# A change to a kernel

A Trainium2 kernel in raw Bass. Each change is traced through the code before it is run; then its result is given, and at the end why.

## The inputs

From the reference program:

~~~python
D_MODEL = 1024
BATCH = 1
SEQ = 256
DEPTH = 1
DEC_BATCH = 8
DEC_SEQ = 8
PAST_LEN = 1024
PAGE_SIZE = 128
HEAD_DIM = 64
MIX_WIDTH = D_MODEL
SB_WIDTH = MIX_WIDTH // 2
DIFF_WIDTH = MIX_WIDTH - SB_WIDTH
SB_HEADS = SB_WIDTH // HEAD_DIM
DIFF_HEADS = DIFF_WIDTH // (2 * HEAD_DIM)
PROJ_WIDTH = 3 * SB_WIDTH + 3 * DIFF_WIDTH
N_EXPERTS = 32
TOP_K = 4
D_FF = D_MODEL
SWIGLU_LIMIT = 7.0
SWIGLU_ALPHA = 1.702
Q_BLOCK = 128
EXPERT_BLOCK = 128
LN_EPS = 1e-5
DEEPNORM_ALPHA = (2.0 * DEPTH) ** 0.25
DEEPNORM_BETA = (8.0 * DEPTH) ** -0.25
NEG_INF = -1e30
kernel_name = "hybrid_sb_diff_moe_deepnorm_step"
~~~

The reference program's inputs, by name, type and shape:

~~~text
x_prompt: float32 [1, 256, 1024]
x_sample: float32 [8, 8, 1024]
cache_sb_k: float32 [1, 80, 128, 8, 64]
cache_sb_v: float32 [1, 80, 128, 8, 64]
cache_diff_k: float32 [1, 80, 128, 4, 2, 64]
cache_diff_v: float32 [1, 80, 128, 4, 128]
page_table: int32 [8, 8]
w_in: float32 [1, 1024, 3072]
lambda_q1: float32 [1, 64]
lambda_k1: float32 [1, 64]
lambda_q2: float32 [1, 64]
lambda_k2: float32 [1, 64]
subln_g: float32 [1, 128]
w_out: float32 [1, 1024, 1024]
ln1_g: float32 [1, 1024]
ln1_b: float32 [1, 1024]
w_router: float32 [1, 1024, 32]
b_router: float32 [1, 32]
w_gate_up: float32 [1, 32, 1024, 2048]
b_gate_up: float32 [1, 32, 2048]
w_down: float32 [1, 32, 1024, 1024]
b_down: float32 [1, 32, 1024]
ln2_g: float32 [1, 1024]
ln2_b: float32 [1, 1024]
~~~

## The kernel

This version passes the check below. Parts that the changes do not touch are left out, as marked.

~~~python
from contextlib import ExitStack
import numpy as np
import concourse.bass as bass
from concourse import mybir
ALU = mybir.AluOpType
ACT = mybir.ActivationFunctionType
AX = mybir.AxisListType
F32 = mybir.dt.float32
I32 = mybir.dt.int32
U32 = mybir.dt.uint32
P = 128
D = 1024
KD = D // P
PROMPT, DEC_B, DEC_T = 256, 8, 8
SAMPLES = DEC_B * DEC_T
TOKENS = PROMPT + SAMPLES
# ... lines 17 to 19 left out
PAST, PAGE = 1024, 128
PAGES = PAST // PAGE
EXPERTS, TOP_K = 32, 4
# ... lines 23 to 26 left out
SLOT = 2048
RING = 12
SEED = 1
# ... lines 30 to 33 left out
Q_SCALE = HD ** -0.5
NEG = -1e30
SLOPES = [2.0 ** (-8.0 * (h + 1) / 4) for h in range(4)]
CONST = {}
# ... lines 38 to 44 left out
def constants():
    t = np.zeros((P, CONST_W), np.float32)
    def put(name, a):
        at, n = CONST[name]
        t[:, at:at + n] = a
    i, j = np.arange(P)[:, None], np.arange(P)[None, :]
    put("ident", i == j)
# ... lines 52 to 61 left out
    own = (n >= 0) & (n < 8)
# ... lines 63 to 67 left out
    put("half", i // 64)
    put("is_c0", c == 0)
    put("is_c1", c == 1)
# ... lines 71 to 87 stand in the diff
    def mark(self, ins, k=1):
        ins.then_inc(self.sem, k)
        self.n += k
        return self
    def link(self, ins):
        self.mark(ins)
        self.wait()
def decoder_step(nc, a, out, consts, scratch):
# ... lines 96 to 99 left out
    with ExitStack() as ctx:
        arena = ctx.enter_context(nc.sbuf_tensor("arena", [P, 52800], F32))
        small_i = ctx.enter_context(nc.sbuf_tensor("small_i", [P, 224], I32))
        psum = ctx.enter_context(nc.psum_tensor("psum", [P, 8, BANK], F32))
        top = [0]
        def sem(name):
            return ctx.enter_context(nc.semaphore(name))
        def room(n, at=None):
            start = top[0] if at is None else at
# ... lines 109 to 113 left out
        slot = [ring[:, s * SLOT:(s + 1) * SLOT] for s in range(RING)]
        tab = room(CONST_W)
        mixT = room(8 * TOKENS).rearrange("p (k t) -> p k t", k=8)
# ... lines 117 to 119 left out
        ident = const["ident"]
# ... lines 121 to 124 left out
        v_new = room(3 * D).rearrange("p (b d) -> p b d", b=3)
        qkT = room(4 * 4 * TOKENS).rearrange("p (n h t) -> p n h t", n=4, h=4)
        q_all = room(DEC_B * 2 * P).rearrange("p (b y r) -> p b y r", b=DEC_B, y=2)
# ... lines 128 to 139 left out
        act_done = sem("act_done")
        dve_done = sem("dve_done")
        pool_done = sem("pool_done")
# ... lines 143 to 149 stand in the diff
        act_own, dve_own = sem("act_own"), sem("dve_own")
        caches = [a[n][0].rearrange(r) for n, r in (
            ("cache_sb_k", "n s h d -> n s (h d)"), ("cache_diff_k", "n s h c d -> n s (h c d)"),
            ("cache_sb_v", "n s h d -> n s (h d)"), ("cache_diff_v", "n s h d -> n s (h d)"))]
# ... lines 154 to 168 stand in the diff
        def load_weights(sp, e, s):
            if s < KD:
                src = a["w_gate_up"][0, bass.ds(e, 1), s * P:(s + 1) * P, :].rearrange("e p n -> (e p) n")
                dst = slot[s]
            else:
                j = s - KD
                src = a["w_down"][0, bass.ds(e, 1), 2 * j * P:(2 * j + 2) * P, :].rearrange("e (r p) n -> p (e r) n", p=P)
                dst = slot[s].rearrange("p (r n) -> p r n", r=2)
            sp.dma_start(dst, src).then_inc(w_loaded[s], 16)
        def rev(t, n):
            return t[:, 0:n][:, ::-1]
        def proj_dst(b, n, rows):
            if n in (2, 5):
                return v_new[rows, b, (n // 3) * 512:(n // 3) * 512 + 512]
            i = {0: 0, 1: 1, 3: 2, 4: 3}[n]
            return qk_rows[rows, b, i * 512:i * 512 + 512]
        lam_in = room(4 * HD, at=proj_end)
        lam_tmp = room(4 * HD, at=proj_end + 4 * HD)
        with nc.Block() as block:
            @block.sync
            def _(sp):
                sp.dma_start(ident, consts[:, 0:P]).then_inc(ident_loaded, 16)
                for b in (2, 0, 1):
                    sp.dma_start(x_in[0:BLOCKS[b][1], b, :], x_dram[b]).then_inc(x_loaded[b], 16)
                for k in range(KD):
                    sp.dma_start(ring[:, k * PROJ:(k + 1) * PROJ], w_in[k * P:(k + 1) * P, :]).then_inc(w_sem[k], 16)
# ... lines 195 to 203 stand in the diff
                evac = {"act": Count(pe, act_done), "dve": Count(pe, dve_done)}
                pe.wait_ge(ident_loaded, 16)
                for n, b in enumerate((2, 0, 1)):
                    t0, nt = BLOCKS[b]
                    pe.wait_ge(x_loaded[b], 16)
                    for g in range(2):
                        if n:
                            evac["act" if g == 0 else "dve"].next()
                        for c in range(4):
                            k = 4 * g + c
                            ins = nc.tensor.transpose(psum[:, 6 + g, c * P:c * P + nt],
                                                      x_in[0:nt, b, k * P:(k + 1) * P], ident[0:nt, 0:nt])
                        done.mark(ins)
                evac["act"].next()
                evac["dve"].next()
# ... lines 219 to 257 left out
            def projection_copies(eng, me, own):
# ... lines 259 to 282 left out
                for n in range(12):
# ... lines 284 to 288 left out
                    src = psum[:, 6 + n % 2, :].rearrange("p (h t) -> p h t", h=4)[:, :, 0:nt]
                    scale = Q_SCALE if i % 2 == 0 else 1.0
                    if b == 2 and i % 2 == 0:
                        eng.wait_ge(pool_done, 1)
# ... lines 293 to 328 left out
        NK = PAST + SAMPLES
        NKP = PAST + P
        NCH = NKP // P
        top[0] = att_at
        kT = [room(4 * 512).rearrange("p (h k) -> p h k", h=4) for _ in range(2)]
        soft, stick, prob = room(NKP), room(NKP), room(NKP)
        wT = [room(NCH * P).rearrange("p (k r) -> p k r", k=NCH) for _ in range(2)]
        q_now = room(2 * P).rearrange("p (y r) -> p y r", y=2)
        o_rows = [room(P) for _ in range(2)]
        o_tmp = room(32).rearrange("p (h q) -> p h q", h=4)
        zeros = room(D)
        cols = room(64)
        one, neg_max, total, factor, coef, neg_lam, lam_e = (
            cols[:, 0:1], cols[:, 1:9], cols[:, 9:17], cols[:, 17:25], cols[:, 25:26], cols[:, 26:27], cols[:, 27:29])
        Z = [psum[:, 0:2, :].rearrange("p b c -> p (b c)"), psum[:, 2:4, :].rearrange("p b c -> p (b c)")]
        BY_KIND = (4, 7)
        ZN = [psum[:, n, 0:64] for n in BY_KIND]
        O = [psum[:, n, 128:256] for n in BY_KIND]
        OT = [psum[:, n, 256:384] for n in BY_KIND]
        copied = {"dve": sem("copied_dve"), "act": sem("copied_act")}
        scored = sem("scored")
        z_ready = [sem("z_sb_ready"), sem("z_diff_ready")]
        q_ready = sem("q_ready")
        log_ready = sem("log_ready")
        stick_ready = sem("stick_ready")
        w_ready = [sem("w_sb_ready"), sem("w_diff_ready")]
# ... lines 355 to 385 stand in the diff
                else:
                    nc.scalar.activation(dst, src, ACT.Copy).then_inc(copied["act"], 1)
            @block.sync
            def _(sp):
                for j in range(4):
                    sp.dma_start(slot[8 + j].rearrange("p (r n) -> p r n", r=2),
# ... lines 392 to 399 stand in the diff
            @block.gpsimd
            def _(pool):
                nc.gpsimd.memset(prob[:, NK:], 0.0).then_inc(pool_done, 1)
                nc.gpsimd.memset(zeros, 0.0).then_inc(pool_done, 1)
                pool.wait_ge(pool_done, 3)
                pool.dma_start(y_dram[EXPERTS * SLOTS:, :].rearrange("(i s) d -> s i d", s=SLOTS),
                               zeros[0:SLOTS, :].rearrange("p (o d) -> p o d", o=1).to_broadcast([SLOTS, MAX_EXTRA, D])
                               ).then_inc(rows_zeroed, 16)
                with pool.Fori(0, DEC_B) as b:
                    pool.wait_ge(z_ready[1], b + SEED)
                    nc.gpsimd.tensor_copy(q_now, q_all[:, bass.ds(b, 1), :, :].rearrange("p b y r -> p (b y) r")
                                          ).then_inc(q_ready, 1)
                pool.wait_ge(rows_zeroed, 16)
            @block.tensor
# ... lines 414 to 484 stand in the diff
                    width = 128 * (qb + 1)
                    if u >= 2:
                        pe.wait_ge(p_free, u - 1)
                    for h in range(nh):
                        hh, at = h0 + h, place(nh, h) * width
                        r = slice(64 * (hh % 2), 64 * (hh % 2) + 64)
                        ins = nc.tensor.matmul(ztile(u)[:, at:at + width],
                                               qkT[r, 2 * y, hh // 2, qb * P:(qb + 1) * P],
                                               qkT[r, 2 * y + 1, hh // 2, 0:width], start=True, stop=True)
                    ins.then_inc(p_scored, 1)
                turns = [0]
                def mix(u):
# ... lines 497 to 499 left out
                    for g in range(2 - y):
# ... lines 501 to 503 left out
                        for c in range(4):
                            ins = nc.tensor.transpose(psum[:, 5 + t % 2, c * P:(c + 1) * P],
                                                      (stick if y == 0 else prob)[:, (4 * g + c) * P:(4 * g + c + 1) * P],
                                                      ident)
# ... lines 508 to 515 left out
                    for h in range(n_out):
                        hh = h0 // (1 + y) + h
                        for kb in range(nkb):
                            if y == 0:
                                dst = psum[64 * (hh % 2):64 * (hh % 2) + 64, 4, (hh // 2) * P:(hh // 2 + 1) * P]
                                v = v_new[:, kb, hh * HD:(hh + 1) * HD]
                            else:
                                dst = psum[:, 7, hh * P:(hh + 1) * P]
                                v = v_new[:, kb, 512 + hh * P:512 + (hh + 1) * P]
                            ins = nc.tensor.matmul(dst, v, wT[y][:, (place(nh, h) if y == 0 else h) * nkb + kb, :],
                                                   start=(kb == 0), stop=(kb == nkb - 1))
                    ins.then_inc(p_mixed, 1)
# ... lines 528 to 536 stand in the diff
                    if u + 2 < 6:
                        score(u + 2)
            @block.scalar
            def _(act):
# ... lines 541 to 577 stand in the diff
                        act.wait_ge(p_scored, u + 1)
                        own.link(nc.scalar.activation(soft[:, 0:PAST], Z[u % 2], ACT.Abs))
                        own.link(nc.scalar.activation(soft[:, 0:PAST], soft[:, 0:PAST], ACT.Exp, scale=-1.0))
                        nc.scalar.activation(soft[:, 0:PAST], soft[:, 0:PAST], ACT.Ln, bias=1.0).then_inc(p_log, 1)
                        act.wait_ge(p_stick, u // 2 + 1)
                        nc.scalar.activation(stick[:, 0:PAST], stick[:, 0:PAST], ACT.Exp).then_inc(p_w[y], 1)
                    else:
                        act.wait_ge(p_max, u // 2 + 1)
                        for h in range(nh):
                            own.mark(nc.scalar.activation(prob[:, h * width:(h + 1) * width],
                                                          prob[:, h * width:(h + 1) * width], ACT.Exp,
                                                          bias=neg_max[:, h:h + 1], accum_out=total[:, h:h + 1]))
                        own.wait()
                        act.nop().then_inc(p_exp, 1)
# ... lines 592 to 598 stand in the diff
                dve.wait_ge(setup_done, 1)
                own.link(nc.vector.tensor_tensor(neg_lam, lam_e[:, 1:2], lam_e[:, 0:1], ALU.subtract))
                own.link(nc.vector.tensor_scalar(neg_lam, neg_lam, -LAM_INIT, None, ALU.add))
# ... lines 602 to 653 stand in the diff
                    y, qb, h0, nh = units[u]
                    dve.wait_ge(p_mixed, u + 1)
                    nc.vector.tensor_copy(mixT[:, 4 * y:4 * y + 4, qb * P:(qb + 1) * P],
                                          psum[:, 7 if y else 4, :].rearrange("p (h q) -> p h q", h=4)
                                          ).then_inc(p_stored, 1)
                for u, (y, qb, h0, nh) in enumerate(units):
# ... lines 660 to 662 left out
                    if y == 0:
                        over = lambda n: tile(n).rearrange("p (o k) -> p o k", o=1).to_broadcast([P, nh, width])
                        dve.wait_ge(p_log, u // 2 + 1)
                        own.link(nc.vector.scalar_tensor_tensor(out=soft[:, 0:PAST], in0=Z[u % 2], scalar=0.0,
                                                                in1=soft[:, 0:PAST], op0=ALU.max, op1=ALU.add))
                        own.link(nc.vector.tensor_tensor(heads(soft), heads(soft), over("pmask"), ALU.mult))
                        for h in range(nh):
                            seg = slice(h * width, (h + 1) * width)
                            own.mark(nc.vector.tensor_tensor_scan(
                                out=rev(stick[:, seg], width), data0=one.to_broadcast([P, width]),
                                data1=rev(soft[:, seg], width), initial=0.0, op0=ALU.mult, op1=ALU.add))
# ... lines 674 to 735 left out
        which = room(3 * 4).rearrange("p (b k) -> p b k", b=3)
# ... lines 737 to 769 left out
        def norm(dve, link, r, nt, n, dst, g, ready, loaded):
# ... lines 771 to 784 left out
            nc.vector.tensor_tensor(dst, r, ln_rows[0:nt, g + 1, :], ALU.add).then_inc(ready, 1)
        with nc.Block() as block:
            @block.sync
            def _(sp):
# ... lines 789 to 792 left out
                sp.dma_start(b_route, a["b_router"].to_broadcast([P, EXPERTS])).then_inc(c_loaded, 16)
                sp.dma_start(b_down[0:EXPERTS, :], a["b_down"][0]).then_inc(c_loaded, 16)
                for i, n in enumerate(("ln1_g", "ln1_b", "ln2_g", "ln2_b")):
                    sp.dma_start(ln_rows[:, i, :], a[n].to_broadcast([P, D])).then_inc(ln_loaded, 16)
# ... lines 797 to 805 left out
            def _(pe):
# ... lines 807 to 861 left out
                for i, b in enumerate((0, 1, 2)):
# ... lines 863 to 865 left out
                    for n in range(2):
                        bank = (4, 5, 6, 7, 4, 5)[2 * i + n]
# ... lines 868 to 871 left out
            def _(act):
# ... lines 873 to 875 left out
                for n in range(3):
                    w = min(BANK, 4 * TOKENS - n * BANK)
                    ins = nc.scalar.activation(r_norm[:, n * BANK:n * BANK + w], psum[:, n, 0:w], ACT.Sqrt,
                                               scale=1.0 / P, bias=norm_cols[:, 0:1])
                    ins.then_inc(root_ready, 1)
                pe_o.next()
                nc.scalar.activation(res[0:64, 0, 512:1024], psum[64:128, 3, :], ACT.Copy).then_inc(half_moved, 1)
# ... lines 883 to 909 left out
            def _(dve):
# ... lines 911 to 942 left out
                for n, b in enumerate(order):
# ... lines 944 to 957 left out
                    nc.vector.tensor_reduce(picked[0:nt, b, :], hot[0:nt, b, :, :].rearrange("p k e -> p e k"),
                                            AX.X, ALU.add).then_inc(picked_ready, 1)
# ... lines 960 to 978 left out
                sixties, item, at, first, tmp, tmp2 = work
# ... lines 980 to 985 left out
                link.link(nc.vector.tensor_tensor_scan(out=end, data0=one_col.to_broadcast([P, EXPERTS]),
                                                       data1=sixties[:, 3, :], initial=0.0, op0=ALU.mult, op1=ALU.add))
# ... lines 988 to 1019 left out
                for i, b in enumerate((0, 1, 2)):
# ... lines 1021 to 1023 left out
                    nc.vector.scalar_tensor_tensor(out=base[0:nt, b, :], in0=x1[0:nt, b, :], scalar=DEEP,
                                                   in1=psum[0:nt, k:k + 2, :].rearrange("p n c -> p (n c)"),
                                                   op0=ALU.mult, op1=ALU.add).then_inc(base_ready, 1)
                dve.wait_ge(table_loaded, 32)
                nc.vector.tensor_scalar(idx_all, idx_all, const["half"], None, ALU.add).then_inc(idx_ready, 1)
# ... lines 1029 to 1059 left out
        w_used = [sem(f"w_used{s}") for s in range(RING)]
# ... lines 1061 to 1069 left out
        with nc.Block() as block:
            @block.sync
            def _(sp):
                def load_bias(e):
                    sp.dma_start(bias_row[0:1, :], a["b_gate_up"][0, bass.ds(e, 1), :]).then_inc(bias_loaded, 16)
# ... lines 1075 to 1085 left out
                with sp.Fori(0, MAX_EXTRA) as j:
                    with sp.If(j < extras):
                        load_item(j + EXPERTS, sp.value_load(extra_dram[bass.ds(j, 1), 0:1], min_val=0,
                                                             max_val=EXPERTS - 1))
            @block.gpsimd
            def _(pool):
                def gather(t):
                    nc.gpsimd.tensor_copy(idx_now, idx_all[:, bass.ds(t, 1)]).then_inc(idx_copied, 1)
                    pool.wait_ge(idx_copied, t + 1)
                    pool.sem_inc(idx_seen, 1)
                    pool.indirect_dma_start(xg, None, x1_dram,
                                            bass.IndirectOffsetOnAxis(ap=idx_now, axis=0)).then_inc(gathered, 16)
# ... lines 1098 to 1103 left out
            def _(pe):
                def turn(t):
                    pe.wait_ge(gathered, 16 * t + 16)
                    for c in range(4):
                        ins = nc.tensor.transpose(psum[:, 2, c * P:(c + 1) * P], xg[:, c * P:(c + 1) * P], ident)
                    ins.then_inc(xg_turned, 1)
# ... lines 1110 to 1148 left out
            def _(act):
                act.sem_inc(y_stored, SEED)
                def body(t):
                    act.wait_ge(gate_clamped, t + 1)
                    nc.scalar.activation(sig, gate_in, ACT.Sigmoid, scale=SIG_ALPHA).then_inc(sig_ready, 1)
                    act.wait_ge(hid_turned, t + 1)
                    nc.scalar.activation(hidT, psum[:, 3, :], ACT.Copy).then_inc(hid_copied, 1)
                    act.wait_ge(w_used[RING - 1], t + 1)
                    act.wait_ge(y_stored, 32 * t + SEED)
                    nc.scalar.activation(y_rows, psum[:, 4, :], ACT.Copy).then_inc(y_copied, 1)
# ... lines 1159 to 1164 left out
            def _(dve):
# ... lines 1166 to 1170 left out
                def body(t):
# ... lines 1172 to 1176 left out
                    nc.vector.scalar_tensor_tensor(out=up_in, in0=up_in, scalar=1.0, in1=gate_in,
                                                   op0=ALU.add, op1=ALU.mult).then_inc(e_dve, 1)
                    dve.wait_ge(e_dve, 2 * t + 2)
                    dve.wait_ge(sig_ready, t + 1)
                    nc.vector.tensor_tensor(hid, up_in, sig, ALU.mult).then_inc(hid_ready, 1)
# ... lines 1182 to 1189 left out
        with nc.Block() as block:
            @block.gpsimd
            def _(pool):
                extras = pool.value_load(count_i[0:1, 0:1], min_val=0, max_val=MAX_EXTRA)
                pool.wait_ge(y_stored, 32 * extras + 32 * EXPERTS + SEED)
                pool.sem_inc(idx_seen, 1)
# ... lines 1196 to 1233 left out
def build(nc, inputs):
# ... lines 1235 to 1241 left out
    outs = [nc.dram_tensor(f"out_{i}", s, mybir.dt.from_np(np.dtype(t)), kind="ExternalOutput").ap()
# ... lines 1243 to 1246 left out
    for i, what in enumerate(("sb_k", "sb_v", "diff_k", "diff_v")):
        flat = "a b t h c d -> (a b t) (h c d)" if what == "diff_k" else "a b t h d -> (a b t) (h d)"
        rows = outs[2 + i].rearrange(flat)
# ... lines 1250 to 1265 left out
~~~

## The check

Each version is built for the chip and then run in the instruction-level simulator with its race detector on. The run must end, and the outputs must be finite and agree with the reference within bounds. A version can fail by a data race, a semaphore race, a deadlock, NaN or inf, wrong values, a read of memory that it has not written, or a refusal by the build. The simulator fills memory that was never written with NaN and refuses most reads of bytes that still belong to an earlier tile. The race detector takes semaphore waits and drains, with what follows from them, as order. Queue order serves between TensorE's matmuls and transposes, except in the row-tile case below; on another engine it does not order a compute instruction's write after an earlier compute instruction's read, whatever the distance. It also counts as data races, when nothing orders them, two engines on one PSUM bank and 32-partition quadrant, reads included; two matmuls from different row tiles of one tiling mode into one bank and quadrant; and two Pool instructions in which different Q7 cores both read or both write the same 16 partitions, the cores being counted from each operand's start partition. A wait on an engine's compute instruction covers its earlier compute instructions. Most reads of SBUF or PSUM bytes last written under another tensor's name are refused, padding included.

## Change 1, to the kernel above

~~~diff
--- before.py
+++ after.py
@@ -71,17 +71,17 @@
     put("row", i)
     return t
 class Count:
-    def __init__(self, eng, sem, per=None):
-        self.eng, self.sem, self.per, self.n, self.turn = eng, sem, per, 0, None
-    def enter(self, turn, per=None):
-        self.turn, self.per, self.first = turn, per if per is not None else self.per, self.n
+    def __init__(self, eng, sem):
+        self.eng, self.sem, self.n, self.turn = eng, sem, 0, None
+    def enter(self, turn, per, start=0):
+        self.turn, self.per, self.first, self.start = turn, per, self.n, start
     def leave(self, turns):
         assert self.n - self.first == self.per, (self.sem, self.n - self.first, self.per)
         self.n = self.first + self.per * turns
         self.turn = None
     def wait(self, back=0):
         v = self.n - back
-        self.eng.wait_ge(self.sem, v if self.turn is None else self.turn * self.per + v)
+        self.eng.wait_ge(self.sem, v if self.turn is None else self.turn * self.per + (v - self.start * self.per))
     def next(self, k=1):
         self.n += k
         self.wait()
@@ -143,7 +143,7 @@
         w_in_used = sem("w_in_used")
         rows_out = sem("rows_out")
         page_loaded = [sem(f"page_loaded{s}") for s in range(8)]
-        slot_used = [sem(f"slot_used{s}") for s in range(RING)]
+        slot_used = {s: sem(f"slot_used{s}") for s in range(4, 8)}
         w_loaded = [sem(f"w_loaded{s}") for s in range(RING)]
         w_out_loaded = sem("w_out_loaded")
         turned = sem("turned")
@@ -154,15 +154,17 @@
         TURNS = 22
         def past_used(sp, b, s):
             if s < 4:
-                sp.wait_ge(turned, TURNS * b + (4 * (s + 1) - TURNS))
+                sp.wait_ge(turned, TURNS * b + ((4, 8, 15, 19)[s] - TURNS))
             else:
                 sp.wait_ge(slot_used[s], b)
-        def load_pages(sp, b, s, reuse=False):
-            pages = [sp.value_load(a["page_table"][bass.ds(b, 1), 4 * (s % 2) + j:4 * (s % 2) + j + 1],
-                                   min_val=0, max_val=caches[0].shape[0] - 1) for j in range(4)]
+        def page_numbers(sp, b):
+            return nc.values_load_multi_w_load_instructions(
+                a["page_table"][bass.ds(b, 1), :], engines=[mybir.EngineType.SP], min_val=0,
+                max_val=caches[0].shape[0] - 1)[1]
+        def load_pages(sp, b, s, pages, reuse=False):
             if reuse:
                 past_used(sp, b, s)
-            for j, page in enumerate(pages):
+            for j, page in enumerate(pages[4 * (s % 2):4 * (s % 2) + 4]):
                 sp.dma_start(slot[s][:, j * 512:(j + 1) * 512],
                              caches[s // 2][bass.ds(page, 1), :, :].rearrange("n s d -> (n s) d")
                              ).then_inc(page_loaded[s], 16)
@@ -195,9 +197,10 @@
                 sp.dma_start(tab[:, P:], consts[:, P:]).then_inc(tab_loaded, 16)
                 for i, n in enumerate(("lambda_q1", "lambda_k1", "lambda_q2", "lambda_k2")):
                     sp.dma_start(lam_in[:, i * HD:(i + 1) * HD], a[n].to_broadcast([P, HD])).then_inc(lam_loaded, 16)
+                pages = page_numbers(sp, 0)
                 for s in range(8):
                     sp.wait_ge(w_in_used, ((s + 1) * SLOT - 1) // PROJ + 1)
-                    load_pages(sp, 0, s)
+                    load_pages(sp, 0, s, pages)
             @block.tensor
             def _(pe):
                 done = Count(pe, pe_done)
@@ -355,31 +358,33 @@
         max_ready = sem("max_ready")
         factor_ready = sem("factor_ready")
         mixed = [sem("mixed_sb"), sem("mixed_diff")]
-        o_copied = sem("o_copied")
+        o_copied = [sem("o_sb_copied"), sem("o_diff_copied")]
         o_turned = [sem("o_sb_turned"), sem("o_diff_turned")]
-        mix_stored = sem("mix_stored")
+        mix_stored = [sem("sb_stored"), sem("diff_stored")]
         setup_done, rows_zeroed = sem("setup_done"), sem("rows_zeroed")
         who = lambda j: "dve" if j % 2 == 0 else "act"
+        KEYS, WEIGHTS = (0, 11), (19, 8)
         units = [(0, 0, 0, 8), (1, 0, 0, 8), (0, 1, 0, 4), (1, 1, 0, 4), (0, 1, 4, 4), (1, 1, 4, 4)]
         def place(nh, h):
             return (h % 2) * (nh // 2) + h // 2
         p_scored, p_turned, p_copied = sem("prompt_scored"), sem("prompt_turned"), sem("prompt_copied")
         p_log, p_stick, p_w = sem("prompt_log"), sem("prompt_stick"), [sem("prompt_sb_weights"), sem("prompt_diff_weights")]
+        recip_done, first_half, reduced = sem("recip_done"), sem("first_half"), sem("reduced")
         p_exp, mix_part = sem("prompt_exp"), sem("mix_part")
         p_max, p_mixed, p_stored = sem("prompt_max"), sem("prompt_mixed"), sem("prompt_stored")
         p_free = sem("prompt_scores_used")
         with nc.Block() as block:
-            def copy_bank(eng, b, j):
-                eng.wait_ge(turned, b * TURNS + (j + 1))
+            def copy_bank(eng, turn, j):
+                eng.wait_ge(turned, turn * TURNS + (j + 1))
                 src = psum[:, 5 + j % 2, :]
-                if j < 16:
-                    y, pg = j // 8, j % 8
-                    eng.wait_ge(scored, 4 * b + (pg // 4 + 1) * y + SEED)
-                    dst, src = kT[pg // 4][:, :, (pg % 4) * P:(pg % 4 + 1) * P], src.rearrange("p (h k) -> p h k", h=4)
+                y, n = next((y, j - KEYS[y]) for y in (0, 1) if 0 <= j - KEYS[y] < PAGES or 0 <= j - WEIGHTS[y] < 3)
+                if 0 <= n < PAGES:
+                    eng.wait_ge(scored, 4 * turn + ((n // 4 + 1) * y + SEED))
+                    dst, src = kT[n // 4][:, :, (n % 4) * P:(n % 4 + 1) * P], src.rearrange("p (h k) -> p h k", h=4)
                 else:
-                    y, n = (j - 16) // 3, (j - 16) % 3
+                    n = j - WEIGHTS[y]
                     k0, k1 = 4 * n, min(4 * n + 4, NCH)
-                    eng.wait_ge(mixed[y], b + SEED)
+                    eng.wait_ge(mixed[y], turn + (SEED - y))
                     dst, src = wT[y][:, k0:k1, :], src.rearrange("p (k r) -> p k r", k=4)[:, 0:k1 - k0, :]
                 if who(j) == "dve":
                     nc.vector.tensor_copy(dst, src).then_inc(copied["dve"], 1)
@@ -392,8 +397,9 @@
                                  a["w_out"][0, 2 * j * P:(2 * j + 2) * P, :].rearrange("(r p) n -> p r n", p=P)
                                  ).then_inc(w_out_loaded, 16)
                 with sp.Fori(1, DEC_B) as b:
-                    for s in (0, 1, 2, 3, 4, 5, 6, 7):
-                        load_pages(sp, b, s, True)
+                    pages = page_numbers(sp, b)
+                    for s in range(8):
+                        load_pages(sp, b, s, pages, True)
                 for s in range(8):
                     past_used(sp, DEC_B, s)
                     load_weights(sp, 0, s)
@@ -414,71 +420,87 @@
             def _(pe):
                 for s in (*z_ready, scored, *mixed, *o_turned):
                     pe.sem_inc(s, SEED)
-                with pe.Fori(0, DEC_B) as b:
-                    ev = lambda j: (copied[who(j)], b * (TURNS // 2) + (j // 2 + 1 + SEED))
-                    def bank_free(j):
-                        if j >= 2:
-                            pe.wait_ge(*ev(j - 2))
-                        else:
-                            pe.wait_ge(copied[who(j)], b * (TURNS // 2) + SEED)
-                    for y in range(2):
-                        for pg in range(PAGES):
-                            j = 8 * y + pg
-                            s = 2 * y + pg // 4
-                            if pg % 4 == 0:
-                                pe.wait_ge(page_loaded[s], 64 * b + 64)
-                            bank_free(j)
-                            for h in range(4):
-                                at = (pg % 4) * 512 + h * P
-                                ins = nc.tensor.transpose(psum[:, 5 + j % 2, h * P:(h + 1) * P],
-                                                          slot[s][:, at:at + P], ident)
-                            ins.then_inc(turned, 1)
-                        if y == 0:
-                            pe.wait_ge(q_ready, b + 1)
-                            pe.wait_ge(stick_ready, 2 * b + SEED)
-                        else:
-                            pe.wait_ge(max_ready, b + SEED)
-                        for c in range(2):
-                            pe.wait_ge(*ev(8 * y + 4 * c + 2))
-                            pe.wait_ge(*ev(8 * y + 4 * c + 3))
-                            for h in range(4):
-                                ins = nc.tensor.matmul(Z[y][32 * h:32 * h + 32, c * 512:(c + 1) * 512],
-                                                       q_now[:, y, 32 * h:32 * h + 32], kT[c][:, h, :],
-                                                       start=True, stop=True)
-                            ins.then_inc(scored, 1)
-                        pe.wait_ge(mix_stored, 2 * b + SEED)
+                def bank_free(turn, j, first=False):
+                    if first and j in (11, 12):
+                        j -= 3
+                    if j >= 2:
+                        pe.wait_ge(copied[who(j)], turn * (TURNS // 2) + ((j - 2) // 2 + 1 + SEED))
+                    else:
+                        pe.wait_ge(copied[who(j)], turn * (TURNS // 2) + SEED)
+                def bank_copied(turn, j):
+                    pe.wait_ge(copied[who(j)], turn * (TURNS // 2) + (j // 2 + 1 + SEED))
+                def score_keys(b, y, first=False):
+                    for pg in range(PAGES):
+                        j = KEYS[y] + pg
+                        s = 2 * y + pg // 4
+                        if pg % 4 == 0:
+                            pe.wait_ge(page_loaded[s], 64 * b + 64)
+                        bank_free(b, j, first)
                         for h in range(4):
-                            ins = nc.tensor.matmul(ZN[y][32 * h:32 * h + 32, :], q_now[:, y, 32 * h:32 * h + 32],
-                                                   qkT[:, 2 * y + 1, h, 256:320], start=True, stop=True)
-                        ins.then_inc(z_ready[y], 1)
-                    for y in range(2):
-                        pe.wait_ge(w_ready[y], b + 1)
-                        for n in range(3):
-                            j = 16 + 3 * y + n
-                            bank_free(j)
-                            chunks = range(4 * n, min(4 * n + 4, NCH))
-                            for k in chunks:
-                                ins = nc.tensor.transpose(psum[:, 5 + j % 2, (k % 4) * P:(k % 4 + 1) * P],
-                                                          (stick if y == 0 else prob)[:, k * P:(k + 1) * P], ident)
-                            ins.then_inc(turned, 1)
-                        for k in range(NCH):
-                            if k % 4 == 0:
-                                pe.wait_ge(*ev(16 + 3 * y + k // 4))
-                                if k < 8:
-                                    pe.wait_ge(page_loaded[4 + 2 * y + k // 4], 64 * b + 64)
-                            for h in range(4):
-                                if k < 8:
-                                    v = slot[4 + 2 * y + k // 4][:, (k % 4) * 512 + h * P:(k % 4) * 512 + (h + 1) * P]
-                                else:
-                                    v = v_new[:, 2, y * 512 + h * P:y * 512 + (h + 1) * P]
-                                ins = nc.tensor.matmul(O[y][32 * h:32 * h + 32, :], wT[y][:, k, 32 * h:32 * h + 32],
-                                                       v, start=(k == 0), stop=(k == NCH - 1))
-                            if k in (3, 7):
-                                ins.then_inc(slot_used[4 + 2 * y + k // 4], 1)
-                        ins.then_inc(mixed[y], 1)
-                    for y in range(2):
-                        pe.wait_ge(o_copied, 2 * b + y + 1)
-                        nc.tensor.transpose(OT[y], o_rows[y], ident).then_inc(o_turned[y], 1)
+                            at = (pg % 4) * 512 + h * P
+                            ins = nc.tensor.transpose(psum[:, 5 + j % 2, h * P:(h + 1) * P],
+                                                      slot[s][:, at:at + P], ident)
+                        ins.then_inc(turned, 1)
+                    if y == 0:
+                        pe.wait_ge(q_ready, b + 1)
+                        pe.wait_ge(stick_ready, 2 * b + SEED)
+                    else:
+                        pe.wait_ge(max_ready, b + SEED)
+                    for c in range(2):
+                        bank_copied(b, KEYS[y] + 4 * c + 2)
+                        bank_copied(b, KEYS[y] + 4 * c + 3)
+                        for h in range(4):
+                            ins = nc.tensor.matmul(Z[y][32 * h:32 * h + 32, c * 512:(c + 1) * 512],
+                                                   q_now[:, y, 32 * h:32 * h + 32], kT[c][:, h, :],
+                                                   start=True, stop=True)
+                        ins.then_inc(scored, 1)
+                    pe.wait_ge(mix_stored[y], b + SEED)
+                    for h in range(4):
+                        ins = nc.tensor.matmul(ZN[y][32 * h:32 * h + 32, :], q_now[:, y, 32 * h:32 * h + 32],
+                                               qkT[:, 2 * y + 1, h, 256:320], start=True, stop=True)
+                    ins.then_inc(z_ready[y], 1)
+                def mix_values(b, y, turn):
+                    pe.wait_ge(w_ready[y], b + 1)
+                    for n in range(3):
+                        j = WEIGHTS[y] + n
+                        bank_free(turn, j)
+                        for k in range(4 * n, min(4 * n + 4, NCH)):
+                            ins = nc.tensor.transpose(psum[:, 5 + j % 2, (k % 4) * P:(k % 4 + 1) * P],
+                                                      (stick if y == 0 else prob)[:, k * P:(k + 1) * P], ident)
+                        ins.then_inc(turned, 1)
+                    for k in range(NCH):
+                        if k % 4 == 0:
+                            bank_copied(turn, WEIGHTS[y] + k // 4)
+                            if k < 8:
+                                pe.wait_ge(page_loaded[4 + 2 * y + k // 4], 64 * b + 64)
+                        for h in range(4):
+                            if k < 8:
+                                v = slot[4 + 2 * y + k // 4][:, (k % 4) * 512 + h * P:(k % 4) * 512 + (h + 1) * P]
+                            else:
+                                v = v_new[:, 2, y * 512 + h * P:y * 512 + (h + 1) * P]
+                            ins = nc.tensor.matmul(O[y][32 * h:32 * h + 32, :], wT[y][:, k, 32 * h:32 * h + 32],
+                                                   v, start=(k == 0), stop=(k == NCH - 1))
+                        if k in (3, 7):
+                            ins.then_inc(slot_used[4 + 2 * y + k // 4], 1)
+                    ins.then_inc(mixed[y], 1)
+                def turn_rows(b, y):
+                    pe.wait_ge(o_copied[y], b + 1)
+                    nc.tensor.transpose(OT[y], o_rows[y], ident).then_inc(o_turned[y], 1)
+                score_keys(0, 0)
+                pe.sem_inc(turned, 3)
+                score_keys(0, 1, first=True)
+                mix_values(0, 0, 0)
+                with pe.Fori(1, DEC_B) as b:
+                    score_keys(b, 0)
+                    turn_rows(b - 1, 0)
+                    mix_values(b - 1, 1, b)
+                    score_keys(b, 1)
+                    turn_rows(b - 1, 1)
+                    mix_values(b, 0, b)
+                pe.sem_inc(turned, 8)
+                turn_rows(DEC_B - 1, 0)
+                mix_values(DEC_B - 1, 1, DEC_B)
+                turn_rows(DEC_B - 1, 1)
                 ztile = lambda u: Z[u % 2]
                 def score(u):
                     y, qb, h0, nh = units[u]
@@ -528,9 +550,10 @@
                 pe.wait_ge(stick_ready, 2 * DEC_B + SEED)
                 score(0)
                 pe.wait_ge(max_ready, DEC_B + SEED)
-                pe.wait_ge(copied["act"], DEC_B * TURNS // 2 + SEED)
-                pe.wait_ge(copied["dve"], DEC_B * TURNS // 2 + SEED)
-                pe.wait_ge(mix_stored, 2 * DEC_B + SEED)
+                pe.wait_ge(copied["act"], DEC_B * TURNS // 2 + 5 + SEED)
+                pe.wait_ge(copied["dve"], DEC_B * TURNS // 2 + 6 + SEED)
+                pe.wait_ge(mix_stored[0], DEC_B + SEED)
+                pe.wait_ge(mix_stored[1], DEC_B + SEED)
                 score(1)
                 for u in range(6):
                     mix(u)
@@ -541,37 +564,47 @@
                 own = Count(act, act_own)
                 act.sem_inc(copied["act"], SEED)
                 nc.scalar.activation(lam_e, lam_cols[:, 0:2], ACT.Exp).then_inc(setup_done, 1)
-                with act.Fori(0, DEC_B) as b:
-                    own.enter(b, 3)
-                    def bank(j):
-                        copy_bank(act, b, j)
-                    for j in (1, 3, 5, 7):
-                        bank(j)
+                def banks(turn, js):
+                    for j in js:
+                        copy_bank(act, turn, j)
+                def rows(b, y):
+                    act.wait_ge(mixed[y], b + 1 + SEED)
+                    act.wait_ge(o_turned[y], b + SEED)
+                    if y:
+                        act.wait_ge(factor_ready, b + 1)
+                    nc.scalar.activation(o_rows[y], O[y], ACT.Copy, scale=factor[:, 0:1] if y else 1.0
+                                         ).then_inc(o_copied[y], 1)
+                def turn(b, first=False):
+                    own.enter(b, 3, 0 if first else 1)
+                    banks(b, (1, 3, 5, 7))
+                    if first:
+                        act.sem_inc(copied["act"], 1)
+                    else:
+                        rows(b - 1, 0)
+                        banks(b, (9,))
                     act.wait_ge(z_ready[0], b + 1 + SEED)
                     own.mark(nc.scalar.activation(soft[:, 0:PAST], Z[0], ACT.Abs))
                     own.link(nc.scalar.activation(soft[:, PAST:NK], ZN[0], ACT.Abs))
-                    bank(9)
                     own.link(nc.scalar.activation(soft[:, 0:NK], soft[:, 0:NK], ACT.Exp, scale=-1.0))
-                    bank(11)
                     nc.scalar.activation(soft[:, 0:NK], soft[:, 0:NK], ACT.Ln, bias=1.0).then_inc(log_ready, 1)
-                    bank(13)
-                    bank(15)
+                    if not first:
+                        rows(b - 1, 1)
+                    banks(b, (11, 13, 15, 17))
                     act.wait_ge(stick_ready, 2 * b + 2 + SEED)
                     nc.scalar.activation(stick[:, 0:NK], stick[:, 0:NK], ACT.Exp).then_inc(w_ready[0], 1)
                     act.wait_ge(max_ready, b + 1 + SEED)
                     nc.scalar.activation(prob[:, 0:NK], prob[:, 0:NK], ACT.Exp, bias=neg_max[:, 0:1],
                                          accum_out=total[:, 0:1]).then_inc(w_ready[1], 1)
-                    bank(17)
-                    bank(19)
-                    act.wait_ge(mixed[0], b + 1 + SEED)
-                    act.wait_ge(o_turned[0], b + SEED)
-                    nc.scalar.activation(o_rows[0], O[0], ACT.Copy).then_inc(o_copied, 1)
-                    bank(21)
-                    act.wait_ge(mixed[1], b + 1 + SEED)
-                    act.wait_ge(o_turned[1], b + SEED)
-                    act.wait_ge(factor_ready, b + 1)
-                    nc.scalar.activation(o_rows[1], O[1], ACT.Copy, scale=factor[:, 0:1]).then_inc(o_copied, 1)
-                    own.leave(DEC_B)
+                    banks(b, (19, 21))
+                turn(0, first=True)
+                own.leave(1)
+                with act.Fori(1, DEC_B) as b:
+                    turn(b)
+                    own.leave(DEC_B - 1)
+                act.sem_inc(copied["act"], 4)
+                rows(DEC_B - 1, 0)
+                banks(DEC_B, (9,))
+                rows(DEC_B - 1, 1)
                 for u, (y, qb, h0, nh) in enumerate(units):
                     width = 128 * (qb + 1)
                     if y == 0:
@@ -592,7 +625,7 @@
             @block.vector
             def _(dve):
                 own = Count(dve, dve_own)
-                for s in (copied["dve"], stick_ready, max_ready, mix_stored):
+                for s in (copied["dve"], stick_ready, max_ready, *mix_stored):
                     dve.sem_inc(s, SEED)
                 own.mark(nc.vector.memset(one, 1.0))
                 own.mark(nc.vector.memset(stick[:, NK:], 0.0))
@@ -602,52 +635,74 @@
                 own.link(nc.vector.scalar_tensor_tensor(out=coef, in0=const["is_c1"], scalar=neg_lam,
                                                         in1=const["is_c0"], op0=ALU.mult, op1=ALU.add))
                 dve.wait_ge(tab_loaded, 16)
-                with dve.Fori(0, DEC_B) as b:
-                    own.enter(b, 9)
+                def banks(turn, js):
+                    for j in js:
+                        copy_bank(dve, turn, j)
+                def factors(b):
+                    dve.wait_ge(w_ready[1], b + 1)
+                    nc.vector.reciprocal(factor[:, 1:2], total[:, 0:1]).then_inc(recip_done, 1)
+                    dve.wait_ge(recip_done, b + 1)
+                    nc.vector.tensor_tensor(factor[:, 0:1], factor[:, 1:2], coef, ALU.mult).then_inc(factor_ready, 1)
+                def store_rows(b, y):
+                    tok = bass.ds(PROMPT + 8 * b, DEC_T)
+                    dve.wait_ge(o_turned[y], b + 1 + SEED)
+                    t = OT[y].rearrange("p (h r) -> p h r", h=4)
+                    if y == 0:
+                        nc.vector.tensor_copy(mixT[0:64, 0:4, tok], t[0:64, :, 0:8]).then_inc(first_half, 1)
+                        nc.vector.tensor_copy(mixT[64:128, 0:4, tok], t[64:128, :, 8:16]).then_inc(mix_stored[0], 1)
+                    else:
+                        nc.vector.tensor_copy(o_tmp, t[:, :, 0:8]).then_inc(mix_part, 1)
+                        dve.wait_ge(mix_part, b + 1)
+                        nc.vector.tensor_tensor(mixT[:, 4:8, tok], t[:, :, 8:16], o_tmp, ALU.add
+                                                ).then_inc(mix_stored[1], 1)
+                def turn(b, first=False):
+                    own.enter(b, 7, 0 if first else 1)
                     own_keys = lambda n: const[n][:, bass.ds(56 - 8 * b, SAMPLES)]
-                    def bank(j):
-                        copy_bank(dve, b, j)
-                    for j in (0, 2, 4, 6, 8, 10):
-                        bank(j)
+                    banks(b, (0, 2, 4, 6))
+                    if first:
+                        dve.sem_inc(copied["dve"], 2)
+                    else:
+                        factors(b - 1)
+                        store_rows(b - 1, 0)
+                        banks(b, (8, 10))
+                    banks(b, (12,))
                     dve.wait_ge(log_ready, b + 1)
                     own.mark(nc.vector.scalar_tensor_tensor(out=soft[:, 0:PAST], in0=Z[0], scalar=0.0,
                                                             in1=soft[:, 0:PAST], op0=ALU.max, op1=ALU.add))
                     own.link(nc.vector.scalar_tensor_tensor(out=soft[:, PAST:NK], in0=ZN[0], scalar=0.0,
                                                             in1=soft[:, PAST:NK], op0=ALU.max, op1=ALU.add))
                     own.link(nc.vector.tensor_tensor(soft[:, PAST:NK], soft[:, PAST:NK], own_keys("nmask"), ALU.mult))
-                    own.link(nc.vector.tensor_tensor_scan(out=rev(stick, NK),
-                                                          data0=one.to_broadcast([P, NK]), data1=rev(soft, NK),
-                                                          initial=0.0, op0=ALU.mult, op1=ALU.add))
+                    banks(b, (14,))
+                    own.link(nc.vector.tensor_tensor_scan(out=rev(stick, NK), data0=one.to_broadcast([P, NK]),
+                                                          data1=rev(soft, NK), initial=0.0,
+                                                          op0=ALU.mult, op1=ALU.add))
                     nc.vector.tensor_tensor(stick[:, 0:PAST], Z[0], stick[:, 0:PAST], ALU.subtract
                                             ).then_inc(stick_ready, 1)
                     own.link(nc.vector.tensor_tensor(stick[:, PAST:NK], ZN[0], stick[:, PAST:NK], ALU.subtract))
                     nc.vector.tensor_tensor(stick[:, PAST:NK], stick[:, PAST:NK], own_keys("nneg"), ALU.add
                                             ).then_inc(stick_ready, 1)
-                    bank(12)
-                    bank(14)
+                    banks(b, (16,))
+                    if not first:
+                        store_rows(b - 1, 1)
+                    banks(b, (18,))
                     dve.wait_ge(z_ready[1], b + 1 + SEED)
                     own.mark(nc.vector.tensor_tensor(prob[:, 0:PAST], Z[1], const["sbias"], ALU.add))
                     own.link(nc.vector.tensor_tensor(prob[:, PAST:NK], ZN[1], own_keys("nbias"), ALU.add))
-                    own.link(nc.vector.tensor_reduce(neg_max[:, 1:2], prob[:, 0:NK], AX.X, ALU.max))
+                    nc.vector.tensor_reduce(neg_max[:, 1:2], prob[:, 0:NK], AX.X, ALU.max).then_inc(reduced, 1)
+                    dve.wait_ge(reduced, b + 1)
                     nc.vector.tensor_scalar(neg_max[:, 0:1], neg_max[:, 1:2], -1.0, None, ALU.mult
                                             ).then_inc(max_ready, 1)
-                    bank(16)
-                    bank(18)
-                    dve.wait_ge(w_ready[1], b + 1)
-                    own.link(nc.vector.reciprocal(factor[:, 1:2], total[:, 0:1]))
-                    nc.vector.tensor_tensor(factor[:, 0:1], factor[:, 1:2], coef, ALU.mult).then_inc(factor_ready, 1)
-                    bank(20)
-                    tok = bass.ds(PROMPT + 8 * b, DEC_T)
-                    dve.wait_ge(o_turned[0], b + 1 + SEED)
-                    t = OT[0].rearrange("p (h r) -> p h r", h=4)
-                    nc.vector.tensor_copy(mixT[0:64, 0:4, tok], t[0:64, :, 0:8]).then_inc(mix_part, 1)
-                    nc.vector.tensor_copy(mixT[64:128, 0:4, tok], t[64:128, :, 8:16]).then_inc(mix_stored, 1)
-                    dve.wait_ge(o_turned[1], b + 1 + SEED)
-                    t = OT[1].rearrange("p (h r) -> p h r", h=4)
-                    nc.vector.tensor_copy(o_tmp, t[:, :, 0:8]).then_inc(mix_part, 1)
-                    dve.wait_ge(mix_part, 2 * b + 2)
-                    nc.vector.tensor_tensor(mixT[:, 4:8, tok], t[:, :, 8:16], o_tmp, ALU.add).then_inc(mix_stored, 1)
-                    own.leave(DEC_B)
+                    banks(b, (20,))
+                turn(0, first=True)
+                own.leave(1)
+                with dve.Fori(1, DEC_B) as b:
+                    turn(b)
+                    own.leave(DEC_B - 1)
+                dve.sem_inc(copied["dve"], 4)
+                factors(DEC_B - 1)
+                store_rows(DEC_B - 1, 0)
+                banks(DEC_B, (8, 10))
+                store_rows(DEC_B - 1, 1)
                 pturn = 0
                 pending = None
                 def store(u):
~~~

### Trace

**Step 1. The hunks.**
- `Count`: `enter` takes `per` and `start`; `wait` subtracts `start * per`.
- `slot_used` becomes a dict for slots 4..7.
- `past_used`: `turned` thresholds for slots 0..3 become 4, 8, 15, 19. `page_numbers` reads all eight pages of a row at once.
- The first page load uses `page_numbers(sp, 0)`.
- `o_copied` and `mix_stored` become pairs; `KEYS = (0, 11)`, `WEIGHTS = (19, 8)`; `recip_done`, `first_half`, `reduced` are new; `copy_bank` is rewritten (PSUM banks 5, 6, `kT`, `wT`).
- The sync loop takes `pages`.
- PE: the decode loop is split into `score_keys`, `mix_values` and `turn_rows`, with turn 0 peeled and a tail. It touches banks 0..7.
- PE prompt entry: new final counts.
- ACT: `rows`, `turn`, a peeled turn and a tail; touches `o_rows`, `soft`, `stick`, `prob`.
- DVE: `factors`, `store_rows`, `turn`, and a tail; touches `factor`, `mixT`, `o_tmp`, `neg_max`.

**Step 2. `Count`.** DVE marks per turn: two for the `soft` sums, one mask, one scan, one for `stick` with `ZN[0]`, and two for `prob`, which makes 7. This matches `own.enter(b, 7, ...)`. ACT marks 3. With n0 earlier marks on DVE, turn 0 waits for n0+k. In the loop, v is n0+7+k, so the wait is 7b + n0+k; b=1 gives n0+7+k and b=7 gives n0+49+k. `leave(DEC_B - 1)` adds 49, for 56 in all. The counts agree.

**Step 3. Bank numbering.** Keys y=0 use j 0..7, weights y=1 use 8..10, keys y=1 use 11..18, weights y=0 use 19..21. That is 22 turns, 11 even and 11 odd. Turn 0 lacks 8, 9, 10. `pe.sem_inc(turned, 3)` makes up three, ACT adds 1 (j=9), DVE adds 2 (j=8, 10). ACT reaches 4+1+4+2=11 and DVE 4+2+5=11. In the tail ACT adds 4 plus j=9, giving 88+5+SEED, and DVE gives 88+6+SEED; both match the prompt waits.

**Step 4. First-turn `bank_free`.** For j=11 the shifted j is 8, which waits on DVE's copy of j=6, although j=11 writes bank 6, last read by ACT's j=7. Is bank 6 free? `score_keys(0, 0)` already ran `bank_copied(b, KEYS[y] + 4 * c + 3)`, which at c=1 is j=7 on ACT, and j=6 on DVE. Both banks are covered, provided these counts mean what they say, which the next step tests.

**Step 5. The compensating increments.** ACT issues `banks(b, (1, 3, 5, 7))` and then `act.sem_inc(copied["act"], 1)` with no wait between. The Trainium skill's PSUM page says a sequencer-only increment may fire after earlier instructions are dispatched but before they complete. With SEED 1, three landed copies and the extra 1, the value is 5, which is what `bank_copied(0, 7)` waits for, while copy 7 may still be writing `kT[1]`. DVE is the same: 1+3+2 = 6, above the 5 waited for, with copy 6 in flight. This is a possible early pass, and different increments can meet one wait. Whether the simulator's `sem_inc` runs ahead this way is not shown in the printed lines. It stays open as a possible fault. PE's own `sem_inc(turned, 3)` comes after waits for copies 6 and 7, so its earlier `turned` increments are observed.

**Step 6. Reuse of `kT` and `wT`.** For keys the wait is `4 * turn + ((n // 4 + 1) * y + SEED)`, with four `scored` increments per turn, as before. For `wT[1]` in turn b, data of b-1 overwrites data of b-2; `mixed[1]` must be b-1+SEED, which is `turn + (SEED - y)`. For `wT[0]` it is b+SEED. Both hold.

**Step 7. Pages.** Slot 0 is read by j 0..3 (count 4), slot 1 by 4..7 (8), slot 2 by 11..14 (15), slot 3 by 15..18 (19). The thresholds are correct. At the end, `past_used(sp, 8, s)` needs 154+4=158 for slot 0, which turn 7 supplies.

**Step 8. Can PE get through turn 1?** The end of `score_keys` has `pe.wait_ge(mix_stored[y], b + SEED)` before the `ZN` matmuls.

Turn 0: y=0 waits for `mix_stored[0]` ≥ 1 and y=1 for `mix_stored[1]` ≥ 1. DVE's `for s in (..., *mix_stored): dve.sem_inc(s, SEED)` supplies both. `mix_values(0, 0, 0)` then needs `w_ready[0]` ≥ 1. ACT gives it after `log_ready` and `stick_ready`, and PE reaches `mixed[0]` = 2.

Turn 1, `score_keys(1, 0)`: ACT and DVE copy j 0..7. Q is ready because `z_ready[1]` is 2, `stick_ready` is 3, and the `Z` matmuls run. The next wait is `mix_stored[0]` ≥ 1+1 = 2. The seed gave 1. The only other increment is in `store_rows(b, 0)`, the `mixT[64:128, ...]` copy. The first such call is `store_rows(b - 1, 0)` in DVE's turn 1, for b-1=0.

That call begins with `dve.wait_ge(o_turned[y], b + 1 + SEED)`, so `o_turned[0]` ≥ 2. PE seeded it to 1. The second increment comes from `turn_rows(0, 0)`. In PE's program that stands after the call it is now inside:

`score_keys(b, 0)`, then `turn_rows(b - 1, 0)`.

**Step 9. Is there a way out of the circle?** PE waits for DVE's store, DVE waits for PE's transpose, and that transpose stands behind the waiting instruction in PE's stream. ACT can run `rows(0, 0)`: `mixed[0]` ≥ 2 and `o_turned[0]` ≥ 1 both hold, so `o_copied[0]` becomes 1. That only satisfies `turn_rows`'s own wait and does not help PE reach it. A standalone `wait_ge` blocks PE's sequencer, and the skill limits PE's reordering to LDWEIGHTS pull-ahead. In the former order the row transposes ended the same turn b, before the next turn's wait, so `2 * b + SEED` could be met. Now they come one turn later while the threshold stayed at b stores. Nothing else printed increments `mix_stored[0]`.

The y=1 wait has the same shape: `score_keys(1, 1)` needs `store_rows(0, 1)`, which needs `turn_rows(0, 1)`, placed after it.

**Step 10. The other new semaphores.** `recip_done` ≥ b+1, `reduced` ≥ b+1 and `mix_part` ≥ b+1 each get one increment per turn. `factors(0)` in DVE's turn 1 needs `w_ready[1]` ≥ 1, given in ACT's turn 0. These close, so DVE does reach `store_rows(0, 0)` and stops there. ACT stops at `banks(1, (9,))`, as `turned` never reaches 32.

**Step 11. Weighing.** The circle in steps 8 and 9 is certain on every schedule, at the first trip of PE's loop. The unordered `sem_inc` of step 5 is earlier in the program but only possible, and depends on how its order is counted. The forecast is a hang in decode turn 1, with PE on `mix_stored[0]` ≥ 2 and DVE on `o_turned[0]` ≥ 2.

Verdict before the run: it deadlocks (chance of passing: 3 in 100).

### Result

The version failed with a semaphore race.

~~~text
SemaphoreRace: PE (I-897) waits for semaphore $148 copied_dve >= 5, which can be met by DVE (I-1736) (incremented it to 5) and also by DVE (I-1737) (incremented it to 7): on hardware the wait may pass after either.
~~~

## Trying a fix

Step 5: with `SEED` 1, DVE's copy j=6 raises `copied_dve` to 5, while the following `sem_inc` of 2 raises it to 7. ACT and both tails repeat it; each lump needs its copies awaited. The circle of steps 8 and 9 would follow: row transposes must precede `mix_stored`.

~~~diff
--- before.py
+++ after.py
@@ -430,5 +430,5 @@
                 def bank_copied(turn, j):
                     pe.wait_ge(copied[who(j)], turn * (TURNS // 2) + (j // 2 + 1 + SEED))
-                def score_keys(b, y, first=False):
+                def score_keys(b, y, first=False, rows=True):
                     for pg in range(PAGES):
                         j = KEYS[y] + pg
@@ -442,4 +442,6 @@
                                                       slot[s][:, at:at + P], ident)
                         ins.then_inc(turned, 1)
+                    if rows:
+                        turn_rows(b - 1, y)
                     if y == 0:
                         pe.wait_ge(q_ready, b + 1)
@@ -487,14 +489,12 @@
                     pe.wait_ge(o_copied[y], b + 1)
                     nc.tensor.transpose(OT[y], o_rows[y], ident).then_inc(o_turned[y], 1)
-                score_keys(0, 0)
+                score_keys(0, 0, rows=False)
                 pe.sem_inc(turned, 3)
-                score_keys(0, 1, first=True)
+                score_keys(0, 1, first=True, rows=False)
                 mix_values(0, 0, 0)
                 with pe.Fori(1, DEC_B) as b:
                     score_keys(b, 0)
-                    turn_rows(b - 1, 0)
                     mix_values(b - 1, 1, b)
                     score_keys(b, 1)
-                    turn_rows(b - 1, 1)
                     mix_values(b, 0, b)
                 pe.sem_inc(turned, 8)
@@ -579,4 +579,5 @@
                     banks(b, (1, 3, 5, 7))
                     if first:
+                        act.wait_ge(copied["act"], 4 + SEED)
                         act.sem_inc(copied["act"], 1)
                     else:
@@ -602,4 +603,5 @@
                     turn(b)
                     own.leave(DEC_B - 1)
+                act.wait_ge(copied["act"], DEC_B * TURNS // 2 + SEED)
                 act.sem_inc(copied["act"], 4)
                 rows(DEC_B - 1, 0)
@@ -661,4 +663,5 @@
                     banks(b, (0, 2, 4, 6))
                     if first:
+                        dve.wait_ge(copied["dve"], 4 + SEED)
                         dve.sem_inc(copied["dve"], 2)
                     else:
@@ -699,4 +702,5 @@
                     turn(b)
                     own.leave(DEC_B - 1)
+                dve.wait_ge(copied["dve"], DEC_B * TURNS // 2 + SEED)
                 dve.sem_inc(copied["dve"], 4)
                 factors(DEC_B - 1)
~~~

Waits for 5 in turn 0 and 89 in the tails put every lump after the copies that PE counts. Placing `turn_rows` after the eight key transposes lets `store_rows` finish before PE waits on `mix_stored`, and before copy 18, which DVE makes only after that store. The totals stay 94 and 95. The remaining risk is a hidden race in the reordered turns or in the left-out prompt lines; a pass is more likely than not. Chance of passing: 72 in 100.

The patched version passed the check.

The run confirms the patch, not the order on a chip, where it was not run. It cures the race: each lump on `copied` follows its copies. Nor does the repaired circle hang; no hunk was tested alone. The patch adds this order: PE waits for `o_copied` before the `Z` matmuls, and ACT and DVE wait for their own copies before each lump. "the eight key transposes" are eight groups of four. PE's lumps on `turned` need no new wait: its waits for copies now order them.

## Why change 1 failed

The check fails a wait that an uncounted increment can meet, unless that increment is ordered after the wait or after the increments it counts. Before the change, only copies raised `copied` after the seed, so nothing bare could stand in for one.

A chip can be harmed too: by the Trainium skill's PSUM page, sequencer instructions wait only for dispatch of earlier engine work, so PE may score from `kT[1]` while copy 6 writes it.

The trace in hindsight. Step 5 found the pair, then left it open because the printed lines do not show whether the simulator's `sem_inc` runs ahead. That was the wrong test: what matters is whether the uncounted increment is ordered, whichever comes first in a run. Step 11 then ranked it "only possible", below a hang in turn 1. The detector reports the possibility itself, and PE meets that wait in turn 0, before the loop.

Step 5 also closed `pe.sem_inc(turned, 3)` by relying on the waits for copies 6 and 7, the very waits that could pass early. Step 4's closure rests on the same waits. Both closures hold in the patched version, where the bare increments come after those copies.

The circle of steps 8 and 9 follows from the printed code but was not reached by the failing run. It has a second arm that the trace left out: for y=1 DVE makes copy 18 only after `store_rows(b - 1, 1)`, so PE would stop at `bank_copied` for j=18, ahead of `mix_stored[1]`. The patched version calls `turn_rows` ahead of both waits.

To carry over. When a peeled loop turn is balanced by a bare `sem_inc` on a semaphore that engine instructions also increment, check, for each wait that does not count it, that it is ordered after that wait or after the increments that the wait counts. A wait by the issuing engine for its own earlier increments is one way to give that order. Rank such a race by where its wait is met, ahead of a later certain hang.
